# A change to a kernel

A Trainium2 kernel in raw Bass. Each change is traced through the code before it is run; then its result is given, and at the end why.

## The inputs

From the reference program:

~~~python
D_MODEL = 2048
BATCH = 1
SEQ = 512
DEPTH = 2
ROPE_THETA = 10000.0
ROPE_DIM = 64
Q_BLOCK = 128
NORM_EPS = 1e-6
NEG_INF = -1e30
DA_HEADS = 4
DA_QK_DIM = 64
DA_V_DIM = 128
DA_WIDTH = DA_HEADS * DA_V_DIM
DA_SUBLN_EPS = 1e-5
SW_HEADS = 16
SW_KV_HEADS = 2
SW_HEAD_DIM = 64
SW_WINDOW = 128
SW_WIDTH = SW_HEADS * SW_HEAD_DIM
SW_KV_WIDTH = SW_KV_HEADS * SW_HEAD_DIM
MLA_HEADS = 4
MLA_NOPE_DIM = 128
MLA_ROPE_DIM = 64
MLA_V_DIM = 128
MLA_Q_RANK = 512
MLA_KV_RANK = 512
MLA_WIDTH = MLA_HEADS * MLA_V_DIM
D_MIX = DA_WIDTH + SW_WIDTH + MLA_WIDTH
IN_SPLITS = (
    2 * DA_HEADS * DA_QK_DIM, 2 * DA_HEADS * DA_QK_DIM, DA_WIDTH, DA_WIDTH,
    SW_WIDTH, SW_KV_WIDTH, SW_KV_WIDTH, SW_WIDTH,
    MLA_Q_RANK, MLA_KV_RANK, MLA_ROPE_DIM, MLA_WIDTH,
)
D_IN = 5952
DEPTH_2 = 1
D_MIX_2 = D_MODEL
POOL_WIDTH = D_MIX_2 // 2
SSM_WIDTH = D_MIX_2 - POOL_WIDTH
POOL_WINDOWS = (2, 4, 8, 16)
N_POOL_GROUPS = len(POOL_WINDOWS)
POOL_GROUP = POOL_WIDTH // N_POOL_GROUPS
def setup_inputs(seed=0):
    out = dict(first_inputs(seed))
    for name, value in second_inputs(seed + 1).items():
        if name != "x":
            out[name + "_2"] = value
    return out
def setup_inputs(seed=0):
    import zlib
    import numpy as np
    out = dict(_drawn_inputs(seed))
    spreads = {}
    factors = {'diff_subln_w': 2.817,
     'sink_logits': 4.522,
     'mla_q_norm_w': 8.0,
     'mla_kv_norm_w': 8.0,
     'norm_gain_2': 8.0,
     'pool_scale_2': 23.295,
     'a_re_2': 64.0,
     'a_im_2': 62.968,
     'log_dt_2': 64.0,
     'b_re_2': 64.0,
     'b_im_2': 64.0,
     'c_re_2': 64.0,
     'c_im_2': 64.0,
     'final_gain_2': 7.711,
     'p_2': 8.0,
     'w_ple_2': 8.0,
     'w_ple_gate_2': 8.0}
    for name, (base, spread) in spreads.items():
        noise = np.random.default_rng([zlib.crc32(name.encode()), seed]).standard_normal(out[name].shape)
        drawn = base * np.exp(spread * noise) if base else spread * noise
        out[name] = __import__('jax').numpy.asarray(drawn.astype(out[name].dtype))
    for name, factor in factors.items():
        out[name] = (out[name] * factor).astype(out[name].dtype)
    return out
~~~

## The kernel

This version passes the check below. Parts that the changes do not touch are left out, as marked.

~~~python
from contextlib import ExitStack
import numpy as np
import concourse.bass as bass
from concourse import mybir
F32 = mybir.dt.float32
F32R = mybir.dt.float32r
BF16 = mybir.dt.bfloat16
I32 = mybir.dt.int32
ALU = mybir.AluOpType
ACT = mybir.ActivationFunctionType
AX = mybir.AxisListType.X
P = 128
T = 512
TT = T // P
D = 2048
KT = D // P
# ... lines 17 to 33 left out
PARAM_LAYOUT = [("pre", 32), ("post", 32), ("sub", 2), ("qn", 8), ("kvn", 8), ("gain2", 16), ("pscale", 8),
                ("dskip", 8), ("fgain", 16), ("sink", 32), ("lam4", 8)]
PARAM_COLS = sum(w for _, w in PARAM_LAYOUT)
POLE_COLS, SSM_COLS = 96, 3072
def feature_major(x):
    return np.asarray(x)[0].T.reshape(KT, P, T).transpose(1, 0, 2)
# ... lines 40 to 118 left out
        self.eng, self.sem, self.n, self.i, self.per = eng, sem, 0, None, 0
    def link(self, ins):
        ins.then_inc(self.sem, 1)
        self.n += 1
        self.eng.wait_ge(self.sem, self.n if self.i is None else self.i * self.per + self.n)
# ... lines 124 to 134 left out
def build_program(nc, x, positions, w_in, w_uq, w_ukv, w_out, p_2, w_in_2, w_pool_2, w_glu_2, w_out_2, w_ple_2,
                  w_ple_gate_2, params, ssm_params, consts, out):
    at, UNITS, ROUNDS = plan_units()
    with ExitStack() as ctx:
        def sb(name, shape, dt=F32):
            return ctx.enter_context(nc.sbuf_tensor(name, shape, dt))
        def sem(name):
            return ctx.enter_context(nc.semaphore(name))
        act_hi = sb("act_hi", [P, KT, T], F32R)
        act_lo = sb("act_lo", [P, KT, T], F32R)
        tiles = sb("tiles", [P, KT, T])
# ... lines 146 to 153 left out
        rstd = sb("rstd", [P, T])
# ... lines 155 to 174 left out
        wide = att[:, 0:8192].rearrange("p (k n) -> p k n", k=KT)
        last_sqs = [rstd[:], sq[:, 1]]
# ... lines 177 to 181 left out
        def C(name, i=0, n=None):
            o, w = c_at[name]
            return col[:, o + i:o + i + (n or 1)]
# ... lines 185 to 215 left out
        gemm_ps = ctx.enter_context(nc.psum_tensor("gemm_ps", [P, 2, T], F32))
        s_ps = ctx.enter_context(nc.psum_tensor("s_ps", [P, 2, T], F32))
        to_ps = ctx.enter_context(nc.psum_tensor("to_ps", [P, 4, T], F32))
        t_ps, o_ps = to_ps[:, 0:2], to_ps[:, 2:4]
        a_scores = [s_ps[:, :, :], to_ps[:, 1:3]]
        x_dram = nc.dram_tensor("x_scratch", [P, KT, T], F32).ap()
        gate_dram = nc.dram_tensor("gate_scratch", [P, KT, T], F32).ap()
        raw_in = [sem(f"raw_in{i}") for i in range(RING)]
        whi_done = sem("whi_done")
        wlo_done = sem("wlo_done")
        mm_done = sem("mm_done")
        bank_taken = [sem("bank0_taken"), sem("bank1_taken")]
        par_in = sem("par_in")
        x_in = [sem(f"x_in{c}") for c in range(4)]
        cst_in = sem("cst_in")
        ready = sem("ready")
        dve_own, act_own = sem("dve_own"), sem("act_own")
        hi_done, act_ready = sem("hi_done"), sem("act_ready")
        sq_done = sem("sq_done")
        ssq_in, ssq_out, sqrt_done, rstd_done = (sem(k) for k in ("ssq_in", "ssq_out", "sqrt_done", "rstd_done"))
        eps_set, last_sq = sem("eps_set"), sem("last_sq")
        rcol_tp, rcol_done = sem("rcol_tp"), sem("rcol_done")
        lat_in, lat_hi, lat_ready = sem("lat_in"), sem("lat_hi"), sem("lat_ready")
        rope_mm, roped = sem("rope_mm"), sem("roped")
        rot_in = [sem(f"rot_in{b}") for b in range(4)]
        gate_tanh, gate_done, gate_out = sem("gate_tanh"), sem("gate_done"), sem("gate_out")
        gates_in, x_back, x_out = sem("gates_in"), sem("x_back"), sem("x_out")
        xnew = sem("xnew")
        scores, shifted, maxed, exped, normed = (sem(k) for k in ("scores", "shifted", "maxed", "exped", "normed"))
        p_tp, p_copied, pv_done, o_taken = (sem(k) for k in ("p_tp", "p_copied", "pv_done", "o_taken"))
        kv_dup = sem("kv_dup")
        kv_taken, v_tp, v_in = sem("kv_taken"), sem("v_tp"), sem("v_in")
        ple_taken = sem("ple_taken")
        trig_in, trig_out = sem("trig_in"), sem("trig_out")
        lam_sum, lam_mm, lam_exp = sem("lam_sum"), sem("lam_mm"), sem("lam_exp")
        sub_sq, sub_mm, sub_var, sub_sqrt = sem("sub_sq"), sem("sub_mm"), sem("sub_var"), sem("sub_sqrt")
        y_ready, sq_sum = sem("y_ready"), sem("sq_sum")
        poles_in, ssm_in, ssm_tp, ssm_tpc = sem("poles_in"), sem("ssm_in"), sem("ssm_tp"), sem("ssm_tpc")
        ssm_exp, ssm_e0 = sem("ssm_exp"), sem("ssm_e0")
        turns_done, ang_done, trig_done, bu_done, bu_read = (sem(k) for k in (
            "turns_done", "ang_done", "trig_done", "bu_done", "bu_read"))
        state_done, ssm_y = sem("state_done"), sem("ssm_y")
        gelu_y, gelu_sq, gelu_in, gelu_tanh, gelu_done = (sem(k) for k in (
            "gelu_y", "gelu_sq", "gelu_in", "gelu_tanh", "gelu_done"))
        g_ready, gates_back, gates_scaled = sem("g_ready"), sem("gates_back"), sem("gates_scaled")
        pool_ready, pool_hi, pool_split = sem("pool_ready"), sem("pool_hi"), sem("pool_split")
# ... lines 262 to 267 stand in the diff
        for l in range(LAYERS):
            order += [f"cq{l}", f"ckv{l}", f"post{l}", f"x{l + 1}"]
        order += ["fin"]
        NORMS = {k: i for i, k in enumerate(order)}
        VERS, total = {}, 0
        for k, n_tiles in [("x0", 16), ("y0", 16), ("x1", 16), ("y1", 16), ("x2", 16), ("g", 8), ("y2", 16), ("h", 16)]:
            VERS[k] = total
            total += n_tiles
        SSQ = {"x0": 1, "cq0": 2, "ckv0": 3, "post0": 4, "x1": 5, "cq1": 6, "ckv1": 7, "post1": 8, "x2": 9, "fin": 10}
        def unit_end(key, units):
            return 2 * RING + 2 * (at[key][0] + units)
        ATT_ITEMS = 48
        FIRST = {"C": 0, "A": 16, "B": 32}
        SCALE = {"A": 64 ** -0.5, "B": 64 ** -0.5, "C": 192 ** -0.5}
        def item(l, br, m):
            return l * ATT_ITEMS + FIRST[br] + m, m // 4, m % 4
        LAST = 16 + 4
        HALF_AT = {br: {h + h // 6 if br != "B" else h: h for h in range(16)} for br in "CAB"}
        GATES_AT = {br: {9: 0, 18: 1} if br != "B" else {8: 0, 16: 1} for br in "CAB"}
        ROPES = {"C": 0, "A": 3, "B": 11}
        ROPE_N = 20
        ROPE_A = (0, 4, 1, 5, 2, 6, 3, 7)
        K_ROPE = (8, 11)
        B_SWAPPED = 7
        gate_rounds, gate_tile = [], []
        GATE_ROUNDS, SPILLED = 8, 4
        Y_ORDER = (12, 13, 14, 15, 0, 1, 2, 3, 4, 5, 6, 7, 8, 9, 10, 11)
        Y_UNITS = (3, 0, 1, 2)
        GROUPS = (1, 2, 3, 0)
        GATE_TURN = (8, 9, 10, 11, 12, 13, 14, 15, 0, 1, 2, 3, 4, 5, 6, 7)
        POOL_LAST = (2, 3, 0, 1)
        for l in range(LAYERS):
            for key, t0 in (("bg1", 8), ("bg0", 4), ("cg", 12), ("ag", 0)):
                for r in range(2):
                    gate_rounds.append(at[(key, l)][1] + r)
                    gate_tile.append(t0 + 2 * r)
        N_PAR = 2
        block = ctx.enter_context(nc.Block())
        @block.sync
        def _(sp):
            def slot_free(u):
                sp.wait_ge(wlo_done, u + 1)
            def load(u, slot, dst, src, inc=32):
                sp.dma_start(dst, src).then_inc(raw_in[slot], inc)
            def two_pairs(key, w, col0):
                u0 = at[key][0]
# ... lines 314 to 317 left out
            def wide_cols(key, w, col0, pairs, after=0):
                u0 = at[key][0] + 4 * after
                with sp.Fori(0, pairs) as i:
# ... lines 321 to 323 left out
            def rotate(l, br, views, first=0):
                for k, (t, sems) in enumerate(views, first):
                    n = l * ROPE_N + ROPES[br] + k
                    for s, v in sems:
                        sp.wait_ge(s, v)
                    if n >= 4:
                        sp.wait_ge(roped, n - 3)
                    for p in range(0, P, 32):
                        sp.dma_start(rot[n % 4][p:p + 32], t[p ^ 32:(p ^ 32) + 32]).then_inc(rot_in[n % 4], 16)
            for l in range(LAYERS):
# ... lines 334 to 356 left out
                if l:
                    sp.wait_ge(ssq_out, SSQ[f"x{l}"])
                rotate(l, "C", [(tiles[:, 9], [(bank_taken[0], at[("uq", l)][1] + 4)]),
                                (tiles[:, 10], [(bank_taken[1], at[("uq", l)][1] + 4)]),
                                (tiles[:, 8], [(bank_taken[1], at[("ckr", l)][1] + 2)])])
# ... lines 362 to 375 left out
                for n in range(8):
                    slot_free(u0 + n)
                    load(None, n % 4, wide_slot(w_raw, n % 4), w[:, 2 * n:2 * n + 2, A_V:A_V + 512])
                    if n in (4, 7):
                        sp.wait_ge(p_tp, l * ATT_ITEMS + 16)
# ... lines 381 to 395 left out
                for n in range(32):
                    slot_free(at[("wo", l)][0] + n)
                    k, c = Y_UNITS[n % 4] * UK, n // 4 * UC
                    load(None, n % 4, w_raw[:, n % 4], wo[:, k:k + UK, c:c + UC])
            w2 = w_in_2[0].rearrange("(k p) f -> p k f", p=P)
            two_pairs(("si", 0), w2, 2048)
            wide_cols(("si", 0), w2, 2048 + 2 * UC, 2, after=2)
            wide_cols(("sg", 0), w2, 3072, 4)
            wide_cols(("pg", 0), w2, 1024, 4)
            wide_cols(("pi", 0), w2, GROUPS[0] * UC, 3)
            wide_cols(("pi", 0), w2, GROUPS[3] * UC, 1, after=3)
            wg = w_glu_2[0].rearrange("(k p) f -> p k f", p=P)
            u0 = at[("glu", 0)][0]
            def wp_load(r):
                u = u0 + wp_unit(r)
                slot_free(u)
                load(None, u % RING, w_raw[:, u % RING, 0:2], w_pool_2[0, GROUPS[r]].rearrange("(k p) f -> p k f", p=P))
            def glu_load(r):
                for j in range(2):
                    u = u0 + glu_unit(r, j)
                    slot_free(u)
                    for half in range(2):
                        c = r * 128 + 1024 - half * 1024
                        load(None, u % RING, w_raw[:, u % RING, :, half * 128:half * 128 + 128],
                             wg[:, j * UK:(j + 1) * UK, c:c + 128], 16)
            wp_load(0)
            wp_load(1)
            glu_load(0)
            wp_load(2)
            glu_load(1)
            wp_load(3)
            for r in range(2, 8):
                glu_load(r)
            wo2 = w_out_2[0].rearrange("(k p) f -> p k f", p=P)
            wp = w_ple_2[0].rearrange("(k p) f -> p k f", p=P)
            u0 = at[("wo2", 0)][0]
            def ple_load(r):
                u = u0 + ple_unit(r)
                slot_free(u)
                load(None, u % RING, w_raw[:, u % RING, 0:2], wp[:, :, r * 256:r * 256 + 256])
            for i in range(8):
                for j in range(4):
                    u = u0 + wo2_unit(i, j)
                    slot_free(u)
                    load(None, u % RING, w_raw[:, u % RING], wo2[:, j * UK:(j + 1) * UK, i * UC:(i + 1) * UC])
                if i:
# ... lines 442 to 451 stand in the diff
        def _(pool):
            pool.nop().then_inc(wlo_done, RING)
            with pool.Fori(0, UNITS // RING) as i:
                for s in range(RING):
                    for half in range(2):
                        k = slice(2 * half, 2 * half + 2)
# ... lines 458 to 463 stand in the diff
            split_to = [0]
            def split_one(u, slot, turn):
                act.wait_ge(raw_in[slot], turn * 32 + 32)
                act.wait_ge(mm_done, u * 2 + 2)
                for k in range(0, UK, 2):
                    act.copy(w_hi[:, slot, k:k + 2], w_raw[:, slot, k:k + 2]).then_inc(whi_done, 1)
            def split_until(u):
                a, b = split_to[0], min(u, UNITS)
                while a < b and (a % RING or b - a < 2 * RING):
                    split_one(a, a % RING, a // RING)
                    a += 1
                if b > a:
                    n = (b - a) // RING
                    with act.Fori(0, n) as i:
                        for s in range(RING):
                            split_one(i * RING + (a + s), s, i + a // RING)
                    a += n * RING
                    while a < b:
                        split_one(a, a % RING, a // RING)
                        a += 1
                split_to[0] = max(split_to[0], b)
            def through(key, units):
                split_until(at[key][0] + units + RING)
            def root(norm):
                i, to = NORMS[norm], rstd_lat if norm[0] == "c" else rstd[:]
                act.wait_ge(eps_set, 1)
                act.activation(C("warm", i), C("eps"), ACT.Sqrt)
                act.wait_ge(ssq_out, i + 1)
                act.activation(to, o_ps[:, 0, :], ACT.Sqrt, bias=C("eps"),
                               scale=1.0 / (512 if norm[0] == "c" else D)).then_inc(sqrt_done, 1)
            def split_act(version, kt, src, scale):
                act.activation(act_hi[:, kt], src, ACT.Copy, scale=scale).then_inc(hi_done, 1)
            def gate_step(n, f):
                act.wait_ge(bank_taken[f], gate_rounds[n] + 2)
                if n:
                    act.wait_ge(gate_done, 2 * n)
                act.activation(tanh_g[:, f], gate[:, f], ACT.Tanh, scale=0.5).then_inc(gate_tanh, 1)
            def gate_store(n):
                act.wait_ge(gate_done, 2 * n + 2)
                act.dma_start(gate_dram[:, gate_tile[n]:gate_tile[n] + 2, :], gate[:, :, :]).then_inc(gate_out, 16)
            def exp_step(l, br, m):
                n, h, qb = item(l, br, m)
                b = n % 2
                sm = small[:, 32 * b:32 * b + 32]
                act.wait_ge(maxed, n + 1)
                if br != "B" and n >= 3:
                    act.wait_ge(p_tp, n - 2)
                if br == "B":
                    w0 = 0 if qb else 128
                    for j in range(4):
                        v = prob[n % 3][:, j * 256 + w0:(j + 1) * 256]
                        act.activation(v, v, ACT.Exp, bias=sm[:, 4 + j:5 + j], scale=SCALE[br],
                                       accum_out=sm[:, 8 + j:9 + j])
                    act.activation(sm[:, 12:16], sm[:, 16:20], ACT.Exp).then_inc(exped, 1)
                else:
                    nk = (qb + 1) * 128
                    for c in range(2 if br == "A" else 1):
                        src = s_ps[:, n % 2, 0:nk] if br == "C" else a_scores[n % 2][:, c, 0:nk]
                        last = act.activation(prob[n % 3][:, c * 512:c * 512 + nk], src, ACT.Exp,
                                              bias=sm[:, 4 + c:5 + c], scale=SCALE[br],
                                              accum_out=sm[:, 8 + c:9 + c])
                    last.then_inc(exped, 1)
            def pt_step(l, br, m):
# ... lines 527 to 531 left out
                if br == "B":
                    v = t_ps[:, :, :].rearrange("p a (s k q) -> p (a s) k q", s=2, k=2)
                    o = prob_t[:, b, :].rearrange("p (a k q) -> p a k q", a=4, k=2)
                    if qb:
                        act.copy(prob_t[:, b, :], t_ps[:, :, :].rearrange("p a n -> p (a n)")).then_inc(p_copied, 1)
                    else:
                        act.copy(o[:, :, 1], v[:, :, 1]).then_inc(p_copied, 1)
                else:
                    nk = (qb + 1) * 128
                    act.copy(prob_t[:, b, 0:nk], t_ps[:, 0, 0:nk]).then_inc(p_copied, 1)
            def split_y(l, i):
                kt = Y_ORDER[i]
                act.wait_ge(y_ready, KT * l + (4 if i < 4 else max(8, i + 1)))
                act.wait_ge(mm_done, unit_end(("ag", l), 8))
                act.activation(act_hi[:, kt], tiles[:, kt], ACT.Copy, scale=0.5).then_inc(hi_done, 1)
# ... lines 547 to 572 left out
            def split_x0(c):
# ... lines 574 to 576 left out
                for kt in range(4 * c, 4 * c + 4):
                    act.activation(act_hi[:, kt], tiles[:, kt], ACT.Copy, scale=C("pre", kt)).then_inc(hi_done, 1)
# ... lines 579 to 597 left out
            for l in range(LAYERS):
                through(("ckv", l), 4)
                root(f"cq{l}")
                for kt in range(4):
# ... lines 602 to 604 left out
                    act.copy(sub_hi[:, kt], tiles[:, 12 + kt]).then_inc(lat_hi, 1)
                through(("uq", l), 4)
                if l == 0:
# ... lines 608 to 611 left out
                    act.activation(C("elam", 0, 4), o_ps[:, 1, 0:4], ACT.Exp).then_inc(lam_exp, 1)
                through(("bg1", l), 2)
                root(f"ckv{l}")
                for kt in range(4):
                    act.wait_ge(lat_in, 8 * l + 4 + kt + 1)
                    act.wait_ge(mm_done, unit_end(("uq", l), 4))
                    act.copy(sub_hi[:, kt], tiles[:, kt]).then_inc(lat_hi, 1)
# ... lines 619 to 639 left out
                for i in range(4, KT):
                    split_y(l, i)
                act.wait_ge(y_ready, KT * (l + 1))
# ... lines 643 to 645 left out
                if l == LAYERS - 1:
# ... lines 647 to 654 left out
                    act.activation(half_sin, ang, ACT.Sin, scale=0.5)
# ... lines 656 to 663 left out
                for kt in range(KT):
                    act.wait_ge(xnew, KT * l + kt + 1)
                    act.wait_ge(mm_done, unit_end(("wo", l), 32))
                    act.activation(act_hi[:, kt], tiles[:, kt], ACT.Copy,
                                   scale=C("pre", 16 + kt) if l == 0 else C("gain2", kt)).then_inc(hi_done, 1)
# ... lines 669 to 679 left out
            def turns(n):
# ... lines 681 to 685 left out
                for h in range(2):
                    mark = own.mark(act.activation(s[:, h * CHUNKS:(h + 1) * CHUNKS], chunk_no, ACT.Identity,
                                                   bias=C("magic", 0), scale=scol[:, 1, 2 * n + h:2 * n + h + 1]))
                own.wait(mark)
                act.activation(s, s, ACT.Identity, bias=C("magic", 1)).then_inc(turns_done, 1)
            def trig(n):
# ... lines 692 to 694 left out
                act.activation(s, s, ACT.Sin, scale=TWO_PI_SAFE)
                act.activation(c, c, ACT.Sin, bias=C("half_pi"), scale=-TWO_PI_SAFE).then_inc(trig_done, 1)
            def gelu_square(k):
                act.wait_ge(gelu_y, k + 1)
                own.link(act.activation(o_ps[:, k % 2], tiles[:, 8 + k], ACT.Square))
                act.activation(o_ps[:, k % 2], o_ps[:, k % 2], ACT.Identity, bias=C("gelu_1"),
                               scale=0.044715).then_inc(gelu_sq, 1)
            def gelu(k):
                act.wait_ge(gelu_in, k + 1)
                act.activation(o_ps[:, k % 2], o_ps[:, k % 2], ACT.Tanh, scale=0.7978845608028654).then_inc(gelu_tanh, 1)
            def gates_out(r):
# ... lines 706 to 708 left out
                for f in range(2):
                    act.wait_ge(mm_done, unit_end(("sg", 0), 4 * r + 3) + f + 1)
                    act.copy(gate_raw[:, f], gemm_ps[:, f, :]).then_inc(bank_taken[f], 1)
# ... lines 712 to 745 left out
            act.dma_start(att[:, 0:8192].rearrange("p (k n) -> p k n", k=KT), gate_dram[:, :, :]).then_inc(gates_back, 16)
            def gate_tanh_step(nth):
# ... lines 748 to 752 left out
                act.activation(tanh_s[nth % 2][:], src, ACT.Tanh, scale=0.5).then_inc(gate_tanh, 1)
            def pool_split_hi(r):
                for k in range(2):
# ... lines 756 to 758 left out
                    act.copy(sub_hi[:, 2 * (r % 2) + k], tiles[:, 2 * GROUPS[r] + k]).then_inc(pool_hi, 1)
# ... lines 760 to 775 left out
            for k in range(8):
                act.activation(act_hi[:, k], tiles[:, 8 + k], ACT.Copy, scale=0.5).then_inc(hi_done, 1)
# ... lines 778 to 785 left out
            def split_y2(kt):
                if kt == 0:
                    act.wait_ge(y_ready, 2 * KT + 1)
                if kt == 8:
                    act.wait_ge(y_ready, 2 * KT + 2)
                    act.wait_ge(mm_done, unit_end(("glu", 0), 20))
                act.activation(act_hi[:, (kt + 8) % 16], tiles[:, kt], ACT.Copy,
                               scale=0.5 if kt < 8 else 0.25).then_inc(hi_done, 1)
            for r in range(8):
# ... lines 795 to 798 left out
                    act.wait_ge(bank_taken[1], at[("glu", 0)][1] + r + 1)
                else:
                    act.wait_ge(pool_ready, 8)
                act.activation(tanh2, gemm_ps[:, 0, :], ACT.Tanh, scale=0.5).then_inc(bank_taken[0], 1)
                if r < 4:
                    gate_tanh_step(8 + 2 * r)
                    gate_tanh_step(9 + 2 * r)
                through(("glu", 0), last + 1)
                if r >= 4:
                    split_y2(2 * r - 8)
                    split_y2(2 * r - 7)
            for kt in range(8, KT):
                split_y2(kt)
            act.dma_start(wide, x_dram[:, :, :]).then_inc(x_back, 16)
            act.dma_start(att[:, 8192:9216].rearrange("p (t d) -> p t d", t=4),
                          p_2[0, 0].rearrange("(t p) d -> p t d", p=P)).then_inc(p_in, 16)
            through(("wo2", 0), 4)
            for k in range(2):
                act.wait_ge(pt_tp, 1)
                act.copy(sub_hi[:, k], t_ps[:, k, :]).then_inc(pt_hi, 1)
            through(("wo2", 0), 38)
            act.wait_ge(mm_done, unit_end(("wo2", 0), 38))
            for kt in range(KT):
                act.wait_ge(bank_taken[kt % 2], at[("wo2", 0)][1] + kt // 2 + 2)
                act.copy(act_hi[:, kt], tiles[:, kt]).then_inc(hi_done, 1)
                if kt in (5, 9):
                    through(("wo2", 0), 39 + kt // 8)
            act.wait_ge(p_in, 16)
            act.wait_ge(pt_tp, 1)
            split_until(at[("pleg", 0)][0] + RING)
            with act.Fori(0, 7) as i:
                u0, r0 = at[("pleg", 0)]
                for s in range(RING - 1):
                    split_one(i * RING + (u0 + RING + s), s, i + (u0 + RING) // RING)
                for f in range(2):
                    if f:
                        split_one(i * RING + (u0 + 2 * RING - 1), RING - 1, i + (u0 + RING) // RING)
                    act.wait_ge(mm_done, i * 8 + (unit_end(("pleg", 0), 3) + f + 1))
                    act.wait_ge(pleg_tanh, i * 2 + (f + 1))
                    act.activation(sq[:, f], gemm_ps[:, f, :], ACT.Tanh, scale=0.5).then_inc(bank_taken[f], 1)
            for f in range(2):
                act.wait_ge(mm_done, unit_end(("pleg", 0), 31) + f + 1)
                act.wait_ge(pleg_tanh, 14 + f + 1)
                act.activation(sq[:, f], gemm_ps[:, f, :], ACT.Tanh, scale=0.5).then_inc(bank_taken[f], 1)
            for f in range(2):
                act.wait_ge(fin_in, f + 1)
# ... lines 845 to 850 stand in the diff
            tt, ts, stt = dve.tensor_tensor, dve.tensor_scalar, dve.scalar_tensor_tensor
            def round_done(key, last_unit, f):
                dve.wait_ge(mm_done, last_unit * 2 + (2 * RING + 2 * at[key][0] + f + 1))
            def take(f, dst, scale=rstd, ps=gemm_ps):
                if scale is None:
                    dve.tensor_copy(dst, gemm_ps[:, f, :]).then_inc(bank_taken[f], 1)
                else:
                    tt(dst, ps[:, f, :], scale[:], ALU.mult).then_inc(bank_taken[f], 1)
            def lo_part(version, kt, scale, place=None):
                dve.wait_ge(hi_done, VERS[version] + (kt if place is None else place) + 1)
                if scale is None:
                    ins = tt(act_lo[:, kt], tiles[:, kt], act_hi[:, kt].bitcast(F32), ALU.subtract)
                else:
                    ins = stt(act_lo[:, kt], tiles[:, kt], scale, act_hi[:, kt].bitcast(F32), ALU.mult, ALU.subtract)
                ins.then_inc(act_ready, 1)
            def square_sum(first):
                for kt in range(4):
                    t = tiles[:, first + kt]
                    if kt == 0:
                        own.link(tt(sq[:, 0], t, t, ALU.mult))
                    else:
                        own.link(tt(sq[:, 1], t, t, ALU.mult))
                        ins = tt(sq[:, 0], sq[:, 0], sq[:, 1], ALU.add)
                        if kt < 3:
                            own.link(ins)
                        else:
                            ins.then_inc(ssq_in, 1)
            def rms(norm):
                to = rstd_lat if norm[0] == "c" else rstd[:]
                dve.wait_ge(sqrt_done, NORMS[norm] + 1)
                dve.reciprocal(to, to).then_inc(rstd_done, 1)
                dve.wait_ge(rstd_done, NORMS[norm] + 1)
            def latent(l, which, first, gain):
                n0 = 8 * l + 4 * which
                for kt in range(5):
                    if kt < 4:
                        stt(tiles[:, first + kt], tiles[:, first + kt], C(gain, 4 * l + kt), rstd_lat,
                            ALU.mult, ALU.mult).then_inc(lat_in, 1)
                    if kt:
                        dve.wait_ge(lat_hi, n0 + kt)
                        tt(sub_lo[:, kt - 1], tiles[:, first + kt - 1], sub_hi[:, kt - 1].bitcast(F32),
                           ALU.subtract).then_inc(lat_ready, 1)
            def gate_take(n, key, r):
                for f in range(2):
                    round_done(key, 4 * r + 3, f)
# ... lines 896 to 898 left out
                    used = n // GATE_ROUNDS * KT + 2 * max(0, n % GATE_ROUNDS - SPILLED)
# ... lines 900 to 902 left out
            def gate_end(n):
                for f in range(2):
                    dve.wait_ge(gate_tanh, 2 * n + f + 1)
                    stt(gate[:, f], tanh_g[:, f], 1.0, gate[:, f], ALU.add, ALU.mult).then_inc(gate_done, 1)
# ... lines 907 to 930 left out
            def max_step(l, br, m):
# ... lines 932 to 937 left out
                if br == "B":
# ... lines 939 to 948 left out
                    own.link(stt(v(4), v(0), -SCALE[br], neg_sink, ALU.mult, ALU.min))
# ... lines 950 to 955 left out
            def norm_step(l, br, m):
# ... lines 957 to 962 left out
                if br == "B":
# ... lines 964 to 966 left out
                    own.link(dve.reciprocal(sm[:, 20:24], sm[:, 8:12]))
                    tt(p, p, sm[:, 20:24].unsqueeze(2).broadcast_to([P, 4, 256 - w0]), ALU.mult).then_inc(normed, 1)
                elif br == "A":
                    own.link(dve.reciprocal(sm[:, 20:22], sm[:, 8:10]))
                    own.link(ts(p1, p1, sm[:, 21:22], C("lam", l), ALU.mult, ALU.mult))
                    stt(p0, p0, sm[:, 20:21], p1, ALU.mult, ALU.subtract).then_inc(normed, 1)
                else:
                    own.link(dve.reciprocal(sm[:, 20:21], sm[:, 8:9]))
                    ts(p0, p0, sm[:, 20:21], None, ALU.mult).then_inc(normed, 1)
            def out_step(l, br, m):
# ... lines 977 to 980 left out
                if br == "B":
                    dve.tensor_copy(tiles[:, 4 + 2 * h:6 + 2 * h], o_ps[:, :, :]).then_inc(o_taken, 1)
                else:
                    dve.tensor_copy(tiles[:, (0 if br == "A" else 12) + h],
                                    o_ps[:, 1 if br == "A" else h % 2, :]).then_inc(o_taken, 1)
# ... lines 986 to 1003 left out
            for b in bank_taken:
                dve.nop().then_inc(b, 1)
# ... lines 1006 to 1012 left out
            def sum_squares(v):
                dve.wait_ge(sq_done, KT * (v + 1))
# ... lines 1015 to 1020 left out
            for kt in range(KT):
# ... lines 1022 to 1026 left out
            def trig_tables():
# ... lines 1028 to 1030 left out
                for i, t in enumerate((sin_t, cos_t)):
                    own.link(ts(turns, angle, 1 / TWO_PI, 0.25 * i, ALU.mult, ALU.add))
                    own.link(ts(turns, turns, MAGIC, -MAGIC, ALU.add, ALU.add))
                    own.link(stt(t[:], turns, -PI_1, angle, ALU.mult, ALU.add))
                    own.link(stt(t[:], turns, -PI_2, t[:], ALU.mult, ALU.add))
                    own.link(stt(t[:], turns, -PI_3, t[:], ALU.mult, ALU.add))
# ... lines 1037 to 1045 left out
            rms("x0")
# ... lines 1047 to 1051 left out
            def pole_angles():
# ... lines 1053 to 1058 left out
                own.link(stt(ang, tmp, -PI_1, ang, ALU.mult, ALU.add))
                own.link(stt(ang, tmp, -PI_2, ang, ALU.mult, ALU.add))
                own.link(stt(ang, tmp, -PI_3, ang, ALU.mult, ALU.add))
# ... lines 1062 to 1069 left out
                dve.reciprocal(den, den).then_inc(ssm_e0, 1)
            def pole_inputs():
# ... lines 1072 to 1074 left out
                own.link(stt(tmp, tmp, -2.0, mag, ALU.mult, ALU.mult))
                own.link(stt(n_re, mag, -1.0, tmp, ALU.add, ALU.add))
# ... lines 1077 to 1087 left out
            for l in range(LAYERS):
                if l:
                    rms(f"x{l}")
# ... lines 1091 to 1098 left out
                dve.nop().then_inc(bank_taken[0], 1)
                round_done(("ckr", l), 3, 1)
                take(1, tiles[:, 8], ps=t_ps)
                for r in range(2):
# ... lines 1103 to 1105 left out
                    if r == 0:
                        rms(f"cq{l}")
# ... lines 1108 to 1119 left out
                rms(f"ckv{l}")
# ... lines 1121 to 1125 left out
                rope(l, "C", [tiles[:, 9]])
# ... lines 1127 to 1133 left out
                        rope(l, "C", [tiles[:, 10], tiles[:, 8]], 1)
                for b, ps in enumerate((s_ps, o_ps)):
# ... lines 1136 to 1145 left out
                def av_take(b):
                    round_done(("av", l), 7, b)
                    for t in range(2):
                        ins = ts(tiles[:, 8 + 2 * b + t], (s_ps, o_ps)[b][:, t, :], C("rcol", 2 * b + t), None, ALU.mult)
# ... lines 1150 to 1169 left out
                own.link(dve.reciprocal(att[:, 2048:4096], att[:, 2048:4096]))
                own.link(stt(y4, y4, C("sub", l), att[:, 2048:4096].rearrange("p (k n) -> p k n", k=4),
                             ALU.mult, ALU.mult))
                for f, dst in enumerate((k_b, v_feat)):
                    round_done(("bkv", l), 3, f)
                    tt(dst, o_ps[:, f, :], rstd[:], ALU.mult).then_inc(kv_taken, 1)
# ... lines 1176 to 1184 left out
                dve.tensor_copy(v_b, o_ps[:, 0, :].rearrange("p (t n) -> p t n", t=4)).then_inc(v_in, 1)
# ... lines 1186 to 1197 left out
                dve.wait_ge(y_ready, KT * l + 8)
# ... lines 1199 to 1202 left out
                for i in range(8, KT + 1):
                    if i < KT:
                        kt = Y_ORDER[i]
                        tt(tiles[:, kt], tiles[:, kt], wide[:, kt], ALU.mult).then_inc(y_ready, 1)
                    if i > 8:
                        dve.wait_ge(y_ready, KT * l + i)
# ... lines 1209 to 1225 left out
                dve.nop().then_inc(ssq_in, 1)
# ... lines 1227 to 1229 left out
                rms(f"post{l}")
                dve.wait_ge(x_back, 16 * (l + 1))
                pre = [C("pre", 16 + kt) if l == 0 else C("gain2", kt) for kt in range(KT)]
                for kt in range(KT + 2):
                    if kt < KT:
                        if kt >= 14:
                            dve.wait_ge(bank_taken[kt % 2], at[("wo", l)][1] + 9)
                        own.link(tt(tiles[:, kt], tiles[:, kt], rstd[:], ALU.mult))
                        stt(tiles[:, kt], tiles[:, kt], C("post", 16 * l + kt), wide[:, kt],
                            ALU.mult, ALU.add).then_inc(xnew, 1)
                    if 1 <= kt <= KT:
                        dve.wait_ge(xnew, KT * l + kt)
                        lo_part(f"x{l + 1}", kt - 1, pre[kt - 1])
                    if kt > 2:
                        dve.wait_ge(sq_done, KT * (l + 1) + kt - 1)
# ... lines 1245 to 1248 left out
                dve.nop().then_inc(ssq_in, 1)
            rms(f"x{LAYERS}")
# ... lines 1251 to 1307 left out
            dve.tensor_copy(cst[:, 256:512], o_ps[:, 0, 0:256])
# ... lines 1309 to 1318 left out
            dve.nop().then_inc(ssm_tp, 1)
            HALVES = [slice(h * CHUNKS, (h + 1) * CHUNKS) for h in range(2)]
            def angles(n):
                c, s = cs_sn[n % 2]
                dve.wait_ge(turns_done, n + 1)
                for k in (1, 2):
                    for h, v in enumerate(HALVES):
                        mark = own.mark(stt(s[:, v], chunk_no, scol[:, k, 2 * n + h:2 * n + h + 1], s[:, v], ALU.mult,
# ... lines 1327 to 1331 left out
            def state_step(n):
# ... lines 1333 to 1372 left out
                dve.nop().then_inc(state_done, 1)
            def gelu_in_y(k):
                y = tiles[:, 8 + k]
                dve.wait_ge(ssm_y, 4 * k + 4)
                stt(y, y, C("dskip", k), o_ps[:, k % 2, :], ALU.mult, ALU.add).then_inc(gelu_y, 1)
            def gelu(k):
                dve.wait_ge(gelu_sq, k + 1)
                tt(o_ps[:, k % 2], o_ps[:, k % 2], tiles[:, 8 + k], ALU.mult).then_inc(gelu_in, 1)
            def gelu_end(k):
                y = tiles[:, 8 + k]
                dve.wait_ge(gelu_tanh, k + 1)
                stt(y, o_ps[:, k % 2], 1.0, y, ALU.add, ALU.mult).then_inc(gelu_done, 1)
            def wp_out(r):
                g = GROUPS[r]
                dve.wait_ge(g_ready, 8)
                for f in range(2):
                    round_done(("glu", 0), wp_unit(r), f)
                    stt(tiles[:, 2 * g + f], (s_ps, t_ps, o_ps, s_ps)[r][:, f, :], C("pscale", 2 * g + f),
                        gates_p[:, 2 * g + f], ALU.mult, ALU.mult).then_inc(wp_taken, 1)
            def pool_tile(k, nth):
# ... lines 1393 to 1399 left out
                stt(v, src, 1.0 / w, v, ALU.mult, ALU.subtract).then_inc(pool_ready, 1)
# ... lines 1401 to 1413 left out
            def silu_gate(nth):
# ... lines 1415 to 1418 left out
                stt(v, tanh_s[nth % 2][:], 1.0, v, ALU.add, ALU.mult).then_inc(g_ready, 1)
            def pool_round(r):
                for f in range(2):
# ... lines 1422 to 1425 left out
                    else:
                        tt(t, (s_ps, t_ps, o_ps)[r - 1][:, f, :], rstd[:], ALU.mult).then_inc(pool_in, 1)
# ... lines 1428 to 1433 left out
            def scale_gate(nth):
                n = GATE_TURN[nth]
                v = gates_s[:, n] if n < 8 else gates_p[:, n - 8]
                tt(v, v, rstd[:], ALU.mult).then_inc(gates_scaled, 1)
# ... lines 1438 to 1464 left out
            for k in range(8):
                dve.wait_ge(hi_done, VERS["g"] + k + 1)
                stt(act_lo[:, k], tiles[:, 8 + k], 0.5, act_hi[:, k].bitcast(F32), ALU.mult,
# ... lines 1468 to 1476 left out
            def lo_y2(kt):
                slot = (kt + 8) % 16
                dve.wait_ge(hi_done, VERS["y2"] + kt + 1)
                stt(act_lo[:, slot], tiles[:, kt], 0.5 if kt < 8 else 0.25, act_hi[:, slot].bitcast(F32),
                    ALU.mult, ALU.subtract).then_inc(act_ready, 1)
            for r in range(8):
# ... lines 1483 to 1485 left out
                stt(tiles[:, 8 + r], tanh2, 1.0, gemm_ps[:, 1, :], ALU.add, ALU.mult).then_inc(bank_taken[1], 1)
# ... lines 1487 to 1500 left out
                if r == 2:
                    dve.wait_ge(wp_taken, 8)
                    dve.nop().then_inc(y_ready, 1)
                if r >= 4:
                    lo_y2(2 * r - 8)
                    lo_y2(2 * r - 7)
            for kt in range(8, KT):
                lo_y2(kt)
            dve.wait_ge(x_back, 16 * (LAYERS + 1))
            def add_residual(i):
                for f in range(2):
                    round_done(("wo2", 0), wo2_unit(i, 3), f)
                    k = 2 * i + f
                    tt(tiles[:, k], gemm_ps[:, f, :], wide[:, k], ALU.add).then_inc(bank_taken[f], 1)
            def ple_take(r):
                round_done(("wo2", 0), ple_unit(r), 1)
                for f in range(2):
                    dve.wait_ge(bank_taken[f], at[("wo2", 0)][1] + r + 2)
                dve.tensor_copy(wide[:, 2 * r:2 * r + 2], (s_ps, o_ps)[r % 2][:, :, :]).then_inc(ple_taken, 1)
            for k in range(2):
                dve.wait_ge(pt_hi, k + 1)
                tt(sub_lo[:, k], t_ps[:, k, :], sub_hi[:, k].bitcast(F32), ALU.subtract).then_inc(pt_ready, 1)
            for i in range(8):
                add_residual(i)
                if 1 <= i < 7:
                    ple_take(i - 1)
            for kt in range(KT):
                lo_part("h", kt, None)
            ple_take(6)
            ple_take(7)
            dve.wait_ge(ple_taken, 8)
            own.link(dve.memset(cos_t[:], 0.0))
            for f in range(2):
                dve.nop().then_inc(pleg_tanh, 1)
            with dve.Fori(0, 7) as i:
                own.enter(i, 6)
                for f in range(2):
                    at_k = bass.ds(i * 1024 + f * 512, T)
                    w, t = wide_flat[:, at_k], tiles_flat[:, at_k]
                    dve.wait_ge(bank_taken[f], i + (at[("pleg", 0)][1] + 2))
                    stt(w, sq[:, f], 1.0, w, ALU.add, ALU.mult).then_inc(pleg_tanh, 1)
                    dve.wait_ge(pleg_tanh, i * 2 + (f + 3))
                    own.link(stt(t, w, 0.5, t, ALU.mult, ALU.add))
                    own.link(tt(sin_t[:], t, t, ALU.mult))
                    own.link(tt(cos_t[:], cos_t[:], sin_t[:], ALU.add))
            own.leave(7)
            dve.nop().then_inc(ssq_in, 1)
            for f in range(2):
                w, t = wide[:, 14 + f], tiles[:, 14 + f]
                dve.wait_ge(bank_taken[f], 7 + (at[("pleg", 0)][1] + 2))
# ... lines 1551 to 1559 stand in the diff
            sub_op = (sub_hi, sub_lo)
            def product(ps, left_hi, left_lo, right_hi, right_lo, first, last):
                pe.matmul(ps, left_hi, right_hi, start=first, stop=False, skip_group_check=True)
                pe.matmul(ps, left_hi, right_lo, start=False, stop=False, skip_group_check=True)
                return pe.matmul(ps, left_lo, right_hi, start=False, stop=last, skip_group_check=True)
            def unit(u, slot, rnd, banks, op, k0, nk, first, last, ps=gemm_ps, ready=None):
                pe.wait_ge(wlo_done, u + (RING + 1))
                for f, jobs in enumerate(banks):
                    if jobs is None:
                        continue
                    if first and jobs and rnd is not None:
                        pe.wait_ge(bank_taken[f], rnd[f] + 1)
                    for n, job in enumerate(jobs):
                        for k in range(nk):
                            st, en = first and k == 0, last and k == nk - 1
                            if ready is not None and f == 0:
                                pe.wait_ge(act_ready, ready + k + 1)
                            a_hi, a_lo = op[0][:, k0 + k], op[1][:, k0 + k]
                            if job[0] == "f":
                                mm = product(ps[:, f, :], job[1](w_hi[:, slot, k]), job[1](w_lo[:, slot, k]),
                                             a_hi, a_lo, st, en)
                            else:
                                _, t, c, w, o = job
                                mm = product(gemm_ps[:, f, o:o + w], a_hi[:, t * 128:(t + 1) * 128],
                                             a_lo[:, t * 128:(t + 1) * 128], w_hi[:, slot, k, c:c + w],
                                             w_lo[:, slot, k, c:c + w], st and n == 0, en)
                    if len(banks) == 1:
                        mm.then_inc(mm_done, 2)
                    elif jobs:
                        mm.then_inc(mm_done, 1)
            def cols(c, n=128):
                return ("f", lambda w: w[:, c:c + n])
            PAIR = [[cols(0)], [cols(128)]]
            def tokens_unit(u, slot, op, k0, first, last):
                pe.wait_ge(wlo_done, u + (RING + 1))
                hi, lo = wide_slot(w_hi, slot), wide_slot(w_lo, slot)
                for t in range(TT):
                    for k in range(2):
                        a_hi, a_lo = (v[:, k0 + k, t * 128:(t + 1) * 128] for v in op)
                        mm = product((s_ps, o_ps)[t // 2][:, t % 2, :], a_hi, a_lo, hi[:, k], lo[:, k],
                                     first and k == 0, last and k == 1)
                    if t % 2:
                        mm.then_inc(mm_done, 1)
            def one_pair(key, p, j, op=wide_op, banks=PAIR, order=(0, 1, 2, 3), ps=gemm_ps, tiles_of=None):
                u0, r0 = at[key]
                unit(p * 4 + (u0 + j), j, [p + r0, p + r0] if ps is gemm_ps else None, banks, op,
# ... lines 1606 to 1614 left out
            def ones_product(norm, squares=(sq[:, 0],), lasts=0):
                pe.wait_ge(ssq_in, SSQ[norm])
                for i, s in enumerate(squares):
                    if i:
                        pe.wait_ge(last_sq, lasts + i)
                    mm = pe.matmul(o_ps[:, 0, :], ones[:], s, start=i == 0, stop=i == len(squares) - 1)
# ... lines 1621 to 1704 left out
            def pv_step(l, br, m):
# ... lines 1706 to 1715 left out
                if br == "B":
                    g = h // 2
                    for s in range(2):
                        for a in range(2):
                            for k in range(0 if qb else 1, 2):
                                mm = pe.matmul(o_ps[64 * a:64 * a + 64, s, q],
# ... lines 1722 to 1724 left out
                else:
                    v0 = 8 if br == "A" else 4
                    for k in range(qb + 1):
                        mm = pe.matmul(o_ps[:, 1 if br == "A" else h % 2, q], tiles[:, v0 + k, h * 128:(h + 1) * 128],
# ... lines 1729 to 1741 left out
            pe.nop().then_inc(mm_done, 2 * RING)
            for l in range(LAYERS):
# ... lines 1744 to 1762 left out
                pe.wait_ge(rstd_done, NORMS[f"x{l}"] + 1)
                for t in range(TT):
                    mm = pe.transpose(t_ps[:, 0, t * 128:(t + 1) * 128], rstd[:, t * 128:(t + 1) * 128], ident)
# ... lines 1766 to 1769 left out
                if l == 0:
                    pe.wait_ge(lam_sum, 1)
                    pe.matmul(o_ps[:, 1, 0:4], ones[0:64, :], C("prod", 0, 4)[0:64], start=True, stop=True)\
# ... lines 1773 to 1820 left out
                for j in range(4):
                    unit(at[("bkv", l)][0] + j, j, None, PAIR, wide_op, j * UK, UK, j == 0, j == 3, o_ps)
# ... lines 1823 to 1826 left out
                for j in range(4):
                    one_pair(("bq", l), 1, j)
                    if j == 1:
                        pe.wait_ge(kv_taken, 2 * l + 2)
                        for t in range(TT):
                            mm = pe.transpose(o_ps[:, 0, t * 128:(t + 1) * 128], v_feat[:, t * 128:(t + 1) * 128], ident)
# ... lines 1833 to 1866 left out
            for n in range(32):
                k, q = n // 4, n % 4
                for r in range(2):
                    mm = pe.matmul(o_ps[32 * q:32 * q + 32, 0, 32 * k:32 * k + 32], bd[:, r, k, 32 * q:32 * q + 32],
# ... lines 1871 to 1895 left out
            def outputs_step(m):
# ... lines 1897 to 1902 left out
                for h in range(2):
                    q = 2 * (m % 2) + h
                    ch = slice(32 * q, 32 * q + 32)
                    y = o_ps[ch, k % 2, :].rearrange("p (j e) -> p e j", e=2)
# ... lines 1907 to 1937 left out
            for j in range(4):
                one_pair(("pi", 0), 3, j, ps=o_ps)
            def wp_product(r):
# ... lines 1941 to 1946 left out
                unit(u, u % RING, None, PAIR, sub_op, 2 * (r % 2), 2, True, True, (s_ps, t_ps, o_ps, s_ps)[r])
# ... lines 1948 to 1968 left out
            def ple_product(r):
# ... lines 1970 to 1972 left out
                unit(u, u % RING, None, PAIR, sub_op, 0, 2, True, True, (s_ps, o_ps)[r % 2])
# ... lines 1974 to 1991 left out
            ones_product("fin", [cos_t[:], rstd[:], sin_t[:]], 2 * LAYERS)
_INS = ["x", "positions", "w_in", "w_uq", "w_ukv", "w_out", "p_2", "w_in_2", "w_pool_2", "w_glu_2", "w_out_2",
        "w_ple_2", "w_ple_gate_2"]
def kernel(**inputs):
# ... lines 1996 to 2009 left out
    args.append(nc.dram_tensor("out_dram", (P, KT, T), _mybir.dt.float32, kind="ExternalOutput").ap())
# ... lines 2011 to 2013 left out
~~~

## The check

Each version is built for the chip and then run in the instruction-level simulator with its race detector on. The run must end, and the outputs must be finite and agree with the reference within bounds. A version can fail by a data race, a semaphore race, a deadlock, NaN or inf, wrong values, a read of memory that it has not written, or a refusal by the build. The simulator fills memory that was never written with NaN and refuses most reads of bytes that still belong to an earlier tile.

## Change 1, to the kernel above

~~~diff
--- before.py
+++ after.py
@@ -262,6 +262,7 @@
         pool_in = sem("pool_in")
         p_in, pt_tp, pt_hi, pt_ready = sem("p_in"), sem("pt_tp"), sem("pt_hi"), sem("pt_ready")
         wp_taken, pleg_tanh = sem("wp_taken"), sem("pleg_tanh")
+        fin_gained, pool_scaled = sem("fin_gained"), sem("pool_scaled")
         fin_in, fin_scaled, fin_out = sem("fin_in"), sem("fin_scaled"), sem("fin_out")
         NORMS = {}
         order = ["x0"]
@@ -442,10 +443,15 @@
                     ple_load(i - 1)
             ple_load(7)
             wide_cols(("pleg", 0), w_ple_gate_2[0].rearrange("(k p) f -> p k f", p=P), 0, 8)
-            for c in range(4):
-                sp.wait_ge(fin_scaled, 4 * c + 4)
-                sp.dma_start(out[:, 4 * c:4 * c + 4, :], tiles[:, 4 * c:4 * c + 4, :]).then_inc(fin_out, 16)
-            sp.wait_ge(fin_out, 64)
+            for c in range(6):
+                sp.wait_ge(fin_scaled, 2 * c + 2)
+                sp.dma_start(out[:, 2 * c:2 * c + 2, :], tiles[:, 2 * c:2 * c + 2, :]).then_inc(fin_out, 16)
+                if c % 2:
+                    k = 12 + c // 2 if c < 5 else 14
+                    sp.wait_ge(pool_scaled, c // 2 + 1 if c < 5 else 4)
+                    n = 1 if c < 5 else 2
+                    sp.dma_start(out[:, k:k + n, :], tiles[:, k:k + n, :]).then_inc(fin_out, 16)
+            sp.wait_ge(fin_out, 144)
             sp.wait_ge(x_out, 32 * LAYERS)
             sp.wait_ge(gate_out, 16 * (SPILLED * LAYERS + 8))
         @block.gpsimd
@@ -458,6 +464,9 @@
                         pool.wait_ge(whi_done, i * (2 * RING) + (2 * s + half + 1))
                         ins = pool.tensor_tensor(w_lo[:, s, k], w_raw[:, s, k], w_hi[:, s, k].bitcast(F32), ALU.subtract)
                     ins.then_inc(wlo_done, 1)
+            pool.wait_ge(fin_gained, 5)
+            for kt in range(12, KT):
+                pool.tensor_tensor(tiles[:, kt], tiles[:, kt], rstd[:], ALU.mult).then_inc(pool_scaled, 1)
         @block.scalar
         def _(act):
             own = Chain(act, act_own)
@@ -845,6 +854,11 @@
                 act.wait_ge(ssq_in, SSQ["fin"])
                 act.activation((rstd, sin_t)[f][:], tiles[:, 14 + f], ACT.Square).then_inc(last_sq, 1)
             root("fin")
+            for kt in range(12, KT):
+                own.link(act.activation(tiles[:, kt], tiles[:, kt], ACT.Copy, scale=C("fgain", kt)))
+                act.nop().then_inc(fin_gained, 1)
+            act.wait_ge(rstd_done, NORMS["fin"] + 1)
+            act.copy(rstd[:], o_ps[:, 1, :]).then_inc(fin_gained, 1)
         @block.vector
         def _(dve):
             own = Chain(dve, dve_own)
@@ -1551,9 +1565,11 @@
                 stt(w, sq[:, f], 1.0, w, ALU.add, ALU.mult).then_inc(pleg_tanh, 1)
                 dve.wait_ge(pleg_tanh, 14 + f + 3)
                 stt(t, w, 0.5, t, ALU.mult, ALU.add).then_inc(fin_in, 1)
-            rms("fin")
-            for kt in range(KT):
-                stt(tiles[:, kt], tiles[:, kt], C("fgain", kt), rstd[:], ALU.mult, ALU.mult).then_inc(fin_scaled, 1)
+            dve.wait_ge(sqrt_done, NORMS["fin"] + 1)
+            dve.reciprocal(o_ps[:, 1, :], rstd[:]).then_inc(rstd_done, 1)
+            dve.wait_ge(rstd_done, NORMS["fin"] + 1)
+            for kt in range(12):
+                stt(tiles[:, kt], tiles[:, kt], C("fgain", kt), o_ps[:, 1, :], ALU.mult, ALU.mult).then_inc(fin_scaled, 1)
         @block.tensor
         def _(pe):
             wide_op = (act_hi, act_lo)
~~~

### Trace

1. The hunks, in order.
- Hunk 1: new semaphores `fin_gained`, `pool_scaled`.
- Hunk 2 (SP): four stores of 4 tiles become six stores of 2 tiles gated by `fin_scaled`, plus three stores of tiles 12 to 15 gated by `pool_scaled`; the `fin_out` wait goes from 64 to 144.
- Hunk 3 (GpSimd): waits `fin_gained >= 5`, multiplies `tiles[:, 12..15]` by `rstd` in place, increments `pool_scaled`.
- Hunk 4 (ScalarE): after `root("fin")`, scales `tiles[:, 12..15]` in place by `C("fgain", kt)`, counts on `fin_gained`, copies `o_ps[:, 1, :]` into `rstd`.
- Hunk 5 (VectorE): `rms("fin")` is written out with the reciprocal going to `o_ps[:, 1, :]`; the final `stt` covers kt 0 to 11 and reads `o_ps[:, 1, :]`.

2. Two more semaphores. The printed `sem(...)` lines give about a hundred names against 256 per NeuronCore. Some lines are left out, so no exact total; the growth is two.

3. SP loop by hand.
- c=0: `fin_scaled >= 2`, tiles 0:2.
- c=1: `>= 4`, tiles 2:4; k=12, `pool_scaled >= 1`, n=1.
- c=3: `>= 8`, tiles 6:8; k=13, `pool_scaled >= 2`, n=1.
- c=5: `>= 12`, tiles 10:12; k=14, `pool_scaled >= 4`, n=2, tiles 14:16.
All 16 tiles are stored once. 6 + 3 = 9 DMAs, 9 × 16 = 144, which equals the final wait. `fin_scaled` gets 12 increments from VectorE alone, `pool_scaled` 4 from GpSimd alone, so every wait value is reached. `fin_out` is waited only at its full count, so early engine completions cannot meet it falsely.

4. Bank of `o_ps[:, 1, :]`. `to_ps` is [P, 4, 512] fp32, 2 KiB per row, one bank per row. `o_ps = to_ps[:, 2:4]`, so `o_ps[:, 0]` is row 2 and `o_ps[:, 1]` is row 3: separate banks, all 128 partitions, all four quadrants.

5. The new write `dve.reciprocal(o_ps[:, 1, :], rstd[:])`. An fp32 write to PSUM by VectorE is a 4-byte dtype, legal. Does it meet an earlier user of row 3? TensorE's last write is `ple_product(7)` into `(s_ps, o_ps)[1]`; `ple_take(7)` waits for it through `round_done`, and `dve.wait_ge(ple_taken, 8)` closes that read on VectorE. `ones_product("fin")` writes row 2 and `root("fin")` reads row 2, a different bank. Its input `rstd` is written by the Sqrt that increments `sqrt_done`, and `dve.wait_ge(sqrt_done, NORMS["fin"] + 1)` = 10 precedes it (order: x0, then four names per layer, fin at index 9). `rstd_done` reaches 10 on its completion. That write is ordered.

6. VectorE's `stt` for kt 0 to 11. One tensor input from SBUF, one from PSUM, a pointer scalar: within the limit of one PSUM tensor input. `dve.wait_ge(rstd_done, 10)` orders the read after the reciprocal. Tiles 0 to 11 were last written under `own.link` in the VectorE loop. Value: tile × fgain × 1/rms, as before.

7. ScalarE's in-place scaling of tiles 12 to 15: is the input final, and are its readers done?
- Tiles 12, 13 are written at i=6 of `dve.Fori(0, 7)` (offsets 6×1024 and 6×1024+512), then squared, all under `own.link`; `dve.nop().then_inc(ssq_in, 1)` follows, and ScalarE passes `act.wait_ge(ssq_in, SSQ["fin"])`.
- Tiles 14, 15 are written with `then_inc(fin_in, 1)` and ScalarE waits `fin_in >= f + 1`.
- The Squares of tiles 14, 15 on ScalarE increment `last_sq`; `ones_product` waits `last_sq` 5 and 6, and `root` waits `ssq_out >= 10`. The increment of `ssq_out` sits in line 1621 onward, which is left out. The Sqrt in `root` needs that matmul, so the Squares are complete before the overwrite.
No new hazard on these four tiles from the printed lines.

8. `fin_gained` count. Four `act.nop().then_inc` and one on the copy: 5. The Trainium skill, PSUM — Partial Sum Buffer, warns that an increment on a nop is no completion signal. Here `own.link` puts `then_inc` on the activation and a `wait_ge` before the nop, so each nop issues after completion. All five come from ScalarE, and `>= 5` needs all of them.

9. The copy `act.copy(rstd[:], o_ps[:, 1, :])`, write side. Readers of old `rstd`: the ones matmul (done before the Sqrt) and the reciprocal, covered by `act.wait_ge(rstd_done, 10)`. The same wait orders the read of row 3 after the reciprocal's write. VectorE's `stt` no longer reads `rstd`. The SBUF side closes on that wait.

10. The same copy, read side. Who else touches row 3 at that time?
- ScalarE: `act.wait_ge(rstd_done, 10)`, then reads row 3, 128 partitions × 512 columns.
- VectorE: `dve.wait_ge(rstd_done, 10)`, then twelve `stt` in a row, each reading row 3, 128 partitions × 512 columns.
Both are released by the same increment. Is there an edge between the copy and any `stt`? The copy increments `fin_gained`, waited only by `pool.wait_ge(fin_gained, 5)`; VectorE never waits on it. The `stt` increment `fin_scaled`, waited only on SP; ScalarE never waits on it. The hunks print both tails in full, and neither holds such a wait.
Can timing keep them apart? ScalarE reaches the copy after four activations of roughly 0.7 µs each, about 3 µs after the Sqrt. VectorE's twelve `stt` at 1×, 512 elements, take roughly 0.65 µs each, about 8 µs starting shortly after the Sqrt. The copy falls inside that span.
The Trainium skill, PSUM — Partial Sum Buffer, states that two different engines on one bank × quadrant at once raise `PSUM_COLLISION`, ScalarE read with VectorE read included, and that colliding readers mostly get wrong data. Both accesses are reads, yet they are two engines on one bank in all four quadrants with nothing ordering them: a PSUM bank conflict. In the old code VectorE read `rstd` in SBUF, so this pair did not exist.

11. GpSimd multiplies. All operands are SBUF fp32, so the ban on PSUM for this engine is respected. The wait at 5 covers the four scaled tiles and the copied `rstd`. Each instruction writes its own tile and reads nothing a previous one wrote. Value: tile × fgain × 1/rms, matching step 6. VectorE touches tiles 0 to 11 only, disjoint bytes.

12. Deadlock. Sqrt → reciprocal → `rstd_done` 10 → copy → `fin_gained` 5 → GpSimd → `pool_scaled` 4 → SP. No wait points backwards, so every engine reaches its end.

13. Weighing. Counts, operand rules and values hold in steps 2 to 9, 11 and 12. The one fault is step 10: the ScalarE copy and the twelve VectorE `stt` read bank row 3 of `to_ps` with no semaphore between them, and the missing order holds on every schedule. The Trainium skill does not say how the simulator's detector treats two unordered reads of a bank, which leaves some room for a pass. The forecast is a data race, reported as a PSUM bank conflict on `o_ps[:, 1, :]` in the final scaling.

Verdict before the run: it fails with a data race (chance of passing: 22 in 100).

### Result

The version failed with a data race.

~~~text
PsumBankConflict: PSUM bank conflict (core 0): Activation READ(to_ps) and the earlier DVE READ(to_ps) both use PSUM bank 7, partitions 0-31, and nothing orders them: the earlier instruction is DVE instruction #1958 and engine Activation is only synchronized with DVE instructions through #1946.
Prior Instruction I-8971 : DVE TensorScalarPtr out=[dt.float32@tiles_set+5632:[[8192, 128], [1, 512]]] in=[dt.float32@tiles_set+5632:[[8192, 128], [1, 512]], dt.float32@col_set+125:[[240, 128], [1, 1]], dt.float32@to_ps_set+1536:[[2048, 128], [1, 512]]] op0=AluOpType.mult reverse0=False op1=AluOpType.mult reverse1=False apply_transpose=False is_tensor_scalar_addr=False is_scalar_tensor_tensor=True is_tensor_tensor_scan=False negate_second_output=False  update:S[fin_scaled]++1
Current Instruction I-4759 : ACT TensorCopy wait:S[rstd_done]>=10 out=[dt.float32@rstd_set:[[512, 128], [1, 512]]] in=[dt.float32@to_ps_set+1536:[[2048, 128], [1, 512]]]  update:S[fin_gained]++1
~~~

## Trying a fix

Step 10 found this: Activation's TensorCopy of `to_ps` offset 1536, bank 7, is ordered only through DVE #1946, while DVE #1958 is a final `stt`. Only one engine may read that bank there; a VectorE copy keeps ScalarE's scaling overlapped, and GpSimd needs its completion.

~~~diff
--- before.py
+++ after.py
@@ -465,5 +465,6 @@
                         ins = pool.tensor_tensor(w_lo[:, s, k], w_raw[:, s, k], w_hi[:, s, k].bitcast(F32), ALU.subtract)
                     ins.then_inc(wlo_done, 1)
-            pool.wait_ge(fin_gained, 5)
+            pool.wait_ge(fin_gained, 4)
+            pool.wait_ge(rstd_done, NORMS["fin"] + 2)
             for kt in range(12, KT):
                 pool.tensor_tensor(tiles[:, kt], tiles[:, kt], rstd[:], ALU.mult).then_inc(pool_scaled, 1)
@@ -858,6 +859,4 @@
                 own.link(act.activation(tiles[:, kt], tiles[:, kt], ACT.Copy, scale=C("fgain", kt)))
                 act.nop().then_inc(fin_gained, 1)
-            act.wait_ge(rstd_done, NORMS["fin"] + 1)
-            act.copy(rstd[:], o_ps[:, 1, :]).then_inc(fin_gained, 1)
         @block.vector
         def _(dve):
@@ -1569,4 +1568,5 @@
             dve.reciprocal(o_ps[:, 1, :], rstd[:]).then_inc(rstd_done, 1)
             dve.wait_ge(rstd_done, NORMS["fin"] + 1)
+            dve.tensor_copy(rstd[:], o_ps[:, 1, :]).then_inc(rstd_done, 1)
             for kt in range(12):
                 stt(tiles[:, kt], tiles[:, kt], C("fgain", kt), o_ps[:, 1, :], ALU.mult, ALU.mult).then_inc(fin_scaled, 1)
~~~

Bank 7 is now written and read by VectorE alone in the tail. The copy follows the completed reciprocal, so its read of bank 7 and its write to `rstd` are ordered. GpSimd waits for four ScalarE increments and `rstd_done` 11, each from one engine. The extra increment comes after the wait for 10, so earlier waits are safe. The remaining risk is a fault hidden in the GpSimd multiplies or stores; it looks small. Chance of passing: 91 in 100.

The patched version passed the check.

The run confirms that VectorE as the bank's one reader in the tail satisfies the check; the patched version was not run on a chip. The patch cures the fault. It moves the copy from ScalarE to VectorE, which now makes it before its twelve `stt`; ScalarE keeps its scaling of tiles 12 to 15. "Only one engine may read that bank there" is too strict: two engines may read it when a semaphore orders them.

## Why change 1 failed

The rule is in the message and in the Trainium skill, PSUM — Partial Sum Buffer: two engines on one bank × quadrant must be ordered, read against read included. The kernel before the change kept the reciprocal in `rstd` in SBUF, so this pair did not exist.

By that page, a chip would raise `PSUM_COLLISION` (status 1004) and the readers would mostly get wrong data if the reads overlap; overlap is likely, not run.

The trace in hindsight. Step 10 decided it, and it holds. The message settles step 13's doubt: the detector refuses two unordered reads of one bank by different engines. Step 10's "The copy falls inside that span" is an estimate from cost formulas, not run; the message gives no times. Step 2's semaphore count, step 5's last TensorE write to row 3 and step 7's `ssq_out` increment rested on left-out lines; the patched version keeps all three unchanged and passes. No second fault was named.

To carry over. When a change makes two engines touch one PSUM bank, list their reads and writes of each bank × quadrant and find an order, through one semaphore or a chain of them, between each pair of accesses from different engines. A shared wait on the producer does not order the two readers against each other.
